# A change to a kernel

A Trainium2 kernel in Tile. Each change is traced through the code before it is run; then its result is given, and at the end why.

## The inputs

From the reference program:

~~~python
D_MODEL = 1024
BATCH = 1
SEQ = 2048
DEPTH = 1
CHUNK = 64
LRU_WIDTH = 512
LRU_HEADS = 8
LRU_HEAD_DIM = LRU_WIDTH // LRU_HEADS
LRU_CONV_WIDTH = 4
LRU_C = 8.0
GMLP_WIDTH = 512
GMLP_GROUPS = 4
GMLP_GROUP_DIM = GMLP_WIDTH // GMLP_GROUPS
GMLP_BLOCK = 128
MIX_WIDTH = LRU_WIDTH + GMLP_WIDTH
IN_COLS = 2 * LRU_WIDTH + 2 * GMLP_WIDTH
D_FF = 3 * D_MODEL
FFN_CONV_WIDTH = 3
N_MOD = 6
EPS = 1e-6
kernel_name = "hybrid_rglru_gmlp_convffn_block"
_first_inputs = setup_inputs
_narrow_inputs = setup_inputs
~~~

The reference program's inputs, by name, type and shape:

~~~text
x: float32 [1, 2048, 1024]
c: float32 [1, 1024]
w_ada: float32 [1, 1024, 6144]
b_ada: float32 [1, 6144]
g_mix_pre: float32 [1, 1024]
g_mix_post: float32 [1, 1024]
w_in: float32 [1, 1024, 2048]
conv_w: float32 [1, 4, 512]
conv_b: float32 [1, 512]
w_rgate: float32 [1, 8, 64, 64]
b_rgate: float32 [1, 8, 64]
w_igate: float32 [1, 8, 64, 64]
b_igate: float32 [1, 8, 64]
lru_a: float32 [1, 512]
v_norm_g: float32 [1, 512]
v_norm_b: float32 [1, 512]
w_spatial: float32 [1, 4, 128, 128]
b_spatial: float32 [1, 4, 128]
g_lru_out: float32 [1, 512]
g_gmlp_out: float32 [1, 512]
w_out: float32 [1, 1024, 1024]
g_ffn_pre: float32 [1, 1024]
g_ffn_post: float32 [1, 1024]
w_up: float32 [1, 1024, 6144]
ffn_conv_w: float32 [1, 3, 6144]
ffn_conv_b: float32 [1, 6144]
w_down: float32 [1, 3072, 1024]
~~~

## The kernel

This version passes the check below. Parts that the changes do not touch are left out, as marked.

~~~python
from contextlib import ExitStack
import numpy as np
import concourse.bass as bass
import concourse.tile as tile
from concourse import mybir
from concourse._compat import with_exitstack
from concourse.masks import make_identity
F32 = mybir.dt.float32
F32R = mybir.dt.float32r
AF = mybir.ActivationFunctionType
ALU = mybir.AluOpType
P = 128
D = 1024
SEQ = 2048
ND = D // P
TC = 512
NC = SEQ // TC
FT = 1024
NFC = SEQ // FT
NF = 24
GROUPS = [(0, 1), (1, 1), (2, 2), (4, 2), (6, 1), (7, 1)]
EPS = 1e-6
_COLS = [("c", 8), ("b_ada", 48), ("g_mix_pre", 8), ("g_mix_post", 8), ("conv_w", 16), ("conv_b", 4),
         ("b_rgate", 4), ("b_igate", 4), ("lru_a", 4), ("g_lru_out", 4), ("g_gmlp_out", 4),
         ("g_ffn_pre", 8), ("g_ffn_post", 8), ("ffn_conv_w", 144), ("ffn_conv_b", 48), ("v_norm_g", 4)]
_OFF = {}
# ... lines 27 to 30 left out
NCOL = _n
@with_exitstack
def block_kernel(ctx: ExitStack, tc: tile.TileContext, xt, cols, rows, wada, wada_r, win_k, win_s, win_v, wgate, wsp, wout, wup, wdown, out):
    nc = tc.nc
    const = ctx.enter_context(tc.tile_pool(name="const", bufs=1))
    tp = hp = ctx.enter_context(tc.tile_pool(name="tp", bufs=36))
    wp = ctx.enter_context(tc.tile_pool(name="wp", bufs=8))
    rw = ctx.enter_context(tc.tile_pool(name="rw", bufs=4))
    lp = ctx.enter_context(tc.tile_pool(name="lp", bufs=3))
    rp = ctx.enter_context(tc.tile_pool(name="rp", bufs=6))
    sp = ctx.enter_context(tc.tile_pool(name="sp", bufs=1))
    mixer_ps = ExitStack()
    ps = mixer_ps.enter_context(tc.tile_pool(name="ps", bufs=4, space=bass.MemoryType.PSUM))
    dram = ctx.enter_context(tc.tile_pool(name="dram", bufs=1, space=bass.MemoryType.DRAM))
    vec, act, pool, pe, sync = nc.vector, nc.scalar, nc.gpsimd, nc.tensor, nc.sync
    def t4(name):
        return tp.tile([P, 2, 512], F32, tag="t4", name=name)
    def y4(name):
        return tp.tile([P, 2, 512], F32R, tag="t4", name=name)
    def h4(name):
        return hp.tile([P, 2, 512], F32R, tag="t4", name=name)
    def psum(name):
        return ps.tile([P, 2, 512], F32, tag="ps", name=name)
    banks = []
    def bank(name):
        return banks[0].tile([P, 512], F32, tag="pf", name=name) if banks else psum(name)[:, 0]
    def bc2(ap):
        return ap.unsqueeze(1).broadcast_to([P, 2, 512])
    def ks(ts, k):
        return ts[k // 2][:, k % 2]
    bg = []
    def tick():
        for g in list(bg):
            try:
                next(g)
            except StopIteration:
                bg.remove(g)
    def drain(*gens):
        for g in gens or list(bg):
            for _ in g:
                pass
            if g in bg:
                bg.remove(g)
    def start(*gens):
        bg.extend(gens)
        return gens
    def wait(n):
        for _ in range(n):
            yield
    prm = const.tile([P, NCOL], F32, name="prm")
    sync.dma_start(out=prm, in_=cols)
    def col(name, j=0):
        o = _OFF[name] + j
        return prm[:, o:o + 1]
    def colr(name, j, n):
        o = _OFF[name] + j
        return prm[:, o:o + n]
    onesf = tp.tile([P, P], F32, tag="t4", name="onesf")
    vec.memset(onesf, 1.0 / D)
    onesD = const.tile([P, P], F32R, name="onesD")
    vec.tensor_copy(out=onesD, in_=onesf)
    ident = const.tile([P, P], F32, name="ident")
    make_identity(nc, ident)
    one = const.tile([P, 1], F32, name="one")
    vec.memset(one, 1.0)
    epst = const.tile([P, 1], F32, name="epst")
    vec.memset(epst, EPS)
    mhalf = const.tile([P, 4], F32, name="mhalf")
    pool.memset(mhalf, -0.5)
    x2d = dram.tile([NFC, P, ND, FT], F32, name="x2d")
    gd = dram.tile([NFC, P, NF, FT], F32, name="gd")
    o2d = dram.tile([2, P, 4, 2, 512], F32, name="o2d")
    def split(hi, lo, src, eng, leng=None):
        if eng == "act":
            act.copy(out=hi, in_=src)
        elif eng == "pool":
            pool.tensor_scalar(out=hi, in0=src, scalar1=1.0, scalar2=0.0, op0=ALU.mult, op1=ALU.add)
        else:
            vec.tensor_copy(out=hi, in_=src)
        (leng or vec).tensor_tensor(out=lo, in0=src, in1=hi.bitcast(F32), op=ALU.subtract)
    def weight(src, shape, name, eng="act", leng=None, mk=None, ahead=200, mkraw=None):
        with tc.high_priority(offset=ahead):
            raw = mkraw(f"{name}_r") if mkraw else rw.tile(shape, F32, tag="wraw", name=f"{name}_r")
            sync.dma_start(out=raw, in_=src)
            if mk is None:
                hi = wp.tile(shape, F32R, tag="w", name=f"{name}_h")
                lo = wp.tile(shape, F32R, tag="w", name=f"{name}_l")
            else:
                hi, lo = mk(shape, f"{name}_h"), mk(shape, f"{name}_l")
            split(hi, lo, raw, eng, leng)
        return hi, lo
    kept = {}
    def weight_once(key, src, shape, name, leng):
        if key in kept:
            with tc.high_priority(offset=200):
                hi = wp.tile(shape, F32R, tag="w", name=f"{name}_h")
                lo = wp.tile(shape, F32R, tag="w", name=f"{name}_l")
# ... lines 128 to 131 left out
        kept[key] = [dram.tile(shape, F32, name=f"kept_{key[0]}{key[1]}_{q}") for q in range(2)]
# ... lines 133 to 135 left out
    def h_like(shape, name):
        return hp.tile(shape, F32R, tag="t4", name=name)
    def mm3(out, w, m, first, last):
        (wh, wl), (mh, ml) = w, m
        pe.matmul(out=out, lhsT=wh, rhs=mh, start=first, stop=False)
        pe.matmul(out=out, lhsT=wh, rhs=ml, start=False, stop=False)
        pe.matmul(out=out, lhsT=wl, rhs=mh, start=False, stop=last)
    def mm3x2(outs, w, ms, first, last):
        (wh, wl) = w
        for o, (mh, ml) in zip(outs, ms):
            pe.matmul(out=o, lhsT=wh, rhs=mh, start=first, stop=False)
            pe.matmul(out=o, lhsT=wh, rhs=ml, start=False, stop=False)
        for o, (mh, ml) in zip(outs, ms):
            pe.matmul(out=o, lhsT=wl, rhs=mh, start=False, stop=last)
    def rms_split(ssum, name, n=512):
        with tc.high_priority(offset=100):
            shl = y4(f"{name}_hl")
            split(shl[:, 0, :n], shl[:, 1, :n], ssum, "dve")
        return shl
    def rms_bcast(shl, scale, name, tag="r2", bufs=2, n=512):
        pt = bank(f"{name}_m")
        for q in range(2):
            pe.matmul(out=pt[:, :n], lhsT=onesD, rhs=shl[:, q, :n], start=(q == 0), stop=(q == 1))
        r = rp.tile([P, 512], F32, tag="r", name=f"{name}_r")
        with tc.high_priority(offset=100):
            act.activation(out=r[:, :n], in_=pt[:, :n], func=AF.Sqrt, scale=scale, bias=epst)
            vec.reciprocal(out=r[:, :n], in_=r[:, :n])
        return r
    class SumSq:
        def __init__(self, name, eng=None):
            self.acc, self.name, self.n, self.eng = None, name, 0, eng or pool
        def add(self, t):
            s = t4(f"{self.name}_s{self.n}")
            self.n += 1
            act.activation(out=s, in_=t, func=AF.Square)
            if self.acc is None:
                self.acc = s
            else:
                self.eng.tensor_tensor(out=self.acc, in0=self.acc, in1=s, op=ALU.add)
        def done(self):
            a = self.acc
            vec.tensor_tensor(out=a[:, 0], in0=a[:, 0], in1=a[:, 1], op=ALU.add)
            return rms_split(a[:, 0], self.name)
    def load_x(src, c, j, name, mk=None):
        x = mk(f"{name}_{j}") if mk else lp.tile([P, 2, 512], F32, tag="ld", name=f"{name}_{j}")
        sync.dma_start(out=x, in_=src[c // 2, :, 2 * j:2 * j + 2, (c % 2) * 512:(c % 2) * 512 + 512])
        return x
    rx = {}
    h = {}
    def x_rms(c, late=2):
        q = SumSq(f"n{c}")
        for j in range(4):
            q.add(load_x(xt, c, j, f"xq{c}"))
            yield
        yield
        hl = q.done()
        yield from wait(late)
        rx[c] = rms_bcast(hl, 1.0, f"n{c}", "rr", 4)
    def build_h(src, c, hl, s, sh, name):
        hi, lo = hl
        r = rx[c]
        for j in range(4):
            x = load_x(src, c, j, name)
            hi.append(h4(f"{name}hi{j}"))
            lo.append(h4(f"{name}lo{j}"))
            for b in range(2):
                d = 2 * j + b
                vec.scalar_tensor_tensor(out=x[:, b], in0=x[:, b], scalar=s[:, d:d + 1], in1=r, op0=ALU.mult, op1=ALU.mult)
                act.activation(out=hi[j][:, b], in_=x[:, b], func=AF.Identity, bias=sh[:, d:d + 1])
            for b in range(2):
                d = 2 * j + b
                vec.scalar_tensor_tensor(out=lo[j][:, b], in0=x[:, b], scalar=sh[:, d:d + 1], in1=hi[j][:, b].bitcast(F32), op0=ALU.add, op1=ALU.subtract)
            yield
    cact = const.tile([P, 8], F32, name="cact")
    act.activation(out=cact, in_=colr("c", 0, 8), func=AF.Silu)
    modc = const.tile([P, 48], F32, name="modc")
    modv = modc.rearrange("p (m k) -> p m k", k=8)
    bav = colr("b_ada", 0, 48).rearrange("p (m k) -> p m k", k=8)
    def ada_task(m, pause=0):
        acc = tp.tile([P, 8, P], F32, tag="t4", name=f"ada_m{m}")
        flat = acc.rearrange("p k c -> p (k c)")
        for kt in range(8):
            w = lp.tile([P, 8 * P], F32, tag="ld", name=f"wada_{m}_{kt}")
            sync.dma_start(out=w, in_=wada_r[m - 2, kt])
            if kt == 0:
                vec.tensor_scalar(out=flat, in0=w, scalar1=cact[:, 0:1], scalar2=None, op0=ALU.mult)
            else:
                vec.scalar_tensor_tensor(out=flat, in0=w, scalar=cact[:, kt:kt + 1], in1=flat, op0=ALU.mult, op1=ALU.add)
            yield from wait(1 + pause)
        yield from wait(5)
        o = modv[:, m]
        for q in range(2):
            pt = bank(f"adaps_m{m}_{q}").rearrange("p (b c) -> p b c", c=P)
            for kb in range(4):
                pe.transpose(out=pt[:, kb], in_=acc[:, 4 * q + kb], identity=ident)
            vec.tensor_reduce(out=o[:, 4 * q:4 * q + 4], in_=pt, axis=mybir.AxisListType.X, op=ALU.add)
        vec.tensor_tensor(out=o, in0=o, in1=bav[:, m], op=ALU.add)
    sm = const.tile([P, 8], F32, name="sm")
    shm = modc[:, 0:8]
    gm = const.tile([P, 8], F32, name="gm")
    sf = const.tile([P, 8], F32, name="sf")
    shf = modc[:, 24:32]
    gf = const.tile([P, 8], F32, name="gf")
    tails = const.tile([P, NC, 4, 3], F32, name="tails")
    hlast = const.tile([P, NC, 4], F32, name="hlast")
    m8sp = const.tile([P, 4], F32, name="m8sp")
    p4sp = const.tile([P, 4], F32, name="p4sp")
    def softplus():
        la = colr("lru_a", 0, 4)
        e1, e2, e3, e4, spl = [const.tile([P, 4], F32, name=f"spt{i}") for i in range(5)]
        vec.scalar_tensor_tensor(out=e1, in0=la, scalar=-1.0, in1=la, op0=ALU.mult, op1=ALU.max)
        act.activation(out=e2, in_=e1, func=AF.Exp, scale=-1.0)
        vec.tensor_scalar(out=e3, in0=e2, scalar1=2.0, scalar2=None, op0=ALU.add)
        vec.reciprocal(out=e3, in_=e3)
        vec.tensor_tensor(out=e2, in0=e2, in1=e3, op=ALU.mult)
        vec.tensor_tensor(out=e3, in0=e2, in1=e2, op=ALU.mult)
        nt = 9
        vec.tensor_scalar(out=e4, in0=e3, scalar1=1.0 / (2 * nt + 1), scalar2=1.0 / (2 * nt - 1), op0=ALU.mult, op1=ALU.add)
        for n in range(nt - 2, -1, -1):
            vec.tensor_tensor(out=e4, in0=e4, in1=e3, op=ALU.mult)
            vec.tensor_scalar(out=e4, in0=e4, scalar1=1.0 / (2 * n + 1), scalar2=None, op0=ALU.add)
        vec.tensor_tensor(out=e4, in0=e4, in1=e2, op=ALU.mult)
        vec.tensor_scalar(out=e1, in0=la, scalar1=-1.0, scalar2=0.0, op0=ALU.mult, op1=ALU.max)
        vec.scalar_tensor_tensor(out=spl, in0=e4, scalar=2.0, in1=e1, op0=ALU.mult, op1=ALU.add)
        vec.tensor_scalar(out=m8sp, in0=spl, scalar1=-8.0, scalar2=None, op0=ALU.mult)
        vec.tensor_scalar(out=p4sp, in0=spl, scalar1=4.0, scalar2=None, op0=ALU.mult)
    cm = {}
    def mixer_consts():
        graw = lp.tile([P, 8, P], F32, tag="ld", name="graw")
        sync.dma_start(out=graw, in_=wgate)
        ghi = tp.tile([P, 8, P], F32R, tag="t4", name="ghi")
        glo = tp.tile([P, 8, P], F32R, tag="t4", name="glo")
        split(ghi, glo, graw, "pool")
        vb = lp.tile([P, 2, 512], F32, tag="ld", name="vb")
        sync.dma_start(out=vb, in_=rows.partition_broadcast(P))
        bw = t4("bw")
        sync.dma_start(out=bw[:, 1], in_=wsp)
        wsT = bw[:, 1].rearrange("p (g i) -> p g i", i=P)
        vec.memset(wsT[64:P, :, 0:64], 0.0)
        pt = psum("bsp")
        for g in range(4):
            pe.matmul(out=pt[:, 0, g * P:(g + 1) * P], lhsT=vb[:, 0, g * P:(g + 1) * P], rhs=wsT[:, g], start=True, stop=True)
        vec.tensor_tensor(out=bw[:, 0], in0=pt[:, 0], in1=vb[:, 1], op=ALU.add)
        cm.update(ghi=ghi, glo=glo, bsp=bw[:, 0], wsT=wsT)
    Y, HU = {}, {}
    last = {}
    def zmm(c, out, w, k):
        hi, lo = h[c]
        mm3(out, (w[0][:, k], w[1][:, k]), (ks(hi, k), ks(lo, k)), k == 0, k == 7)
    def zblock(c, b, out):
        w = weight_once(("s", b), win_s[b], [P, 8, P], f"win{c}_{b}", pool if b % 2 else vec)
        for k in range(8):
            zmm(c, out, w, k)
    def lru_conv(c, blk, pb, ab):
        w = [col("conv_w", t * 4 + blk) for t in range(4)]
        act.activation(out=ab, in_=pb, func=AF.Identity, scale=w[3], bias=col("conv_b", blk))
        for t, s in ((2, 1), (1, 2), (0, 3)):
            vec.scalar_tensor_tensor(out=ab[:, s:], in0=pb[:, :512 - s], scalar=w[t], in1=ab[:, s:], op0=ALU.mult, op1=ALU.add)
        if c < NC - 1:
            vec.tensor_copy(out=tails[:, c, blk], in_=pb[:, 509:512])
        if c > 0:
            tl = tails[:, c - 1, blk]
            for t, s in ((2, 1), (1, 2), (0, 3)):
                vec.scalar_tensor_tensor(out=ab[:, :s], in0=tl[:, 3 - s:], scalar=w[t], in1=ab[:, :s], op0=ALU.mult, op1=ALU.add)
# ... lines 300 to 313 left out
    def lru_scan(c):
        H = HU[c][0]
# ... lines 316 to 335 left out
    def lru_gate_out(c, j, pt):
        g = t4(f"gg{c}_{j}")
        last["gelu"] = act.activation(out=g, in_=pt, func=AF.Gelu_apprx_tanh)
        return g
    def v_proj(c):
# ... lines 341 to 354 left out
        V = []
# ... lines 356 to 360 left out
    def v_norm(c, V):
        st = sp.tile([P, 4, 6], F32, tag="bst", name=f"bst{c}")
        ag = sp.tile([P, 4, 2], F32, tag="bag", name=f"bag{c}")
        rv = sp.tile([P, 4], F32, tag="rv", name=f"rv{c}")
# ... lines 365 to 367 left out
        vec.tensor_scalar(out=rv, in0=ag[:, :, 1], scalar1=EPS, scalar2=None, op0=ALU.add)
        pool.tensor_tensor(out=rv, in0=rv, in1=mhalf, op=ALU.pow)
        nm = sp.tile([P, 4], F32, tag="nm", name=f"nm{c}")
        vec.scalar_tensor_tensor(out=nm, in0=ag[:, :, 0], scalar=-1.0, in1=rv, op0=ALU.mult, op1=ALU.mult)
# ... lines 372 to 389 left out
    def mixer_z(c, first=None):
        gates = []
        if first is None:
            A = []
            for j in range(2):
                pt = psum(f"lx{c}_{j}")
                a = t4(f"xc{c}_{j}")
                for b in range(2):
                    zblock(c, 2 * j + b, pt[:, b])
                    if b:
                        for e in range(2):
                            lru_conv(c, 2 * j + e, pt[:, e], a[:, e])
                    tick()
                A.append(a)
                gates.append(lru_gates(c, j, a))
                next(gates[j])
            G = []
        else:
            A, G = first
            for j in range(2):
                gates.append(lru_gates(c, j, A[j]))
                next(gates[j])
        V = v_proj(c)
        for j in range(len(G), 2):
            pt = psum(f"lg{c}_{j}")
            for b in range(2):
                zblock(c, 4 + 2 * j + b, pt[:, b])
                tick()
            G.append(lru_gate_out(c, j, pt))
        for g in gates:
            for _ in g:
                pass
        with tc.issue_after(last["gate"].ins):
            v_norm(c, V)
        lru_scan(c)
        U = HU[c][1]
        for j in range(2):
            pool.tensor_tensor(out=HU[c][0][j], in0=HU[c][0][j], in1=G[j], op=ALU.mult)
        for j in range(2):
            pt = psum(f"u{c}_{j}")
            for b in range(2):
                zblock(c, 8 + 2 * j + b, pt[:, b])
                tick()
            u = t4(f"uu{c}_{j}")
            act.activation(out=u, in_=pt, func=AF.Gelu_apprx_tanh)
            U.append(u)
        spatial(c, V, U)
    def norm_scale(c, late=2):
        qs = []
        for tiles, name in zip(HU[c], (f"rl{c}", f"rg{c}")):
            qs.append(SumSq(name))
            for t in tiles:
                qs[-1].add(t)
            yield
        hls = [q.done() for q in qs]
        yield from wait(late)
        rs = [rms_bcast(hl, 2.0, f"r{n}{c}") for n, hl in zip("lg", hls)]
        yield
        for tiles, gname, r in zip(HU[c], ("g_lru_out", "g_gmlp_out"), rs):
            for j in range(2):
# ... lines 450 to 452 left out
                yield
    def norm_split(c):
        Y[c] = []
        mk = y4 if c == NC - 1 else h4
        for tiles, name in zip(HU[c], (f"rl{c}", f"rg{c}")):
            for j in range(2):
                yt = mk(f"{name}h{j}"), mk(f"{name}l{j}")
                split(yt[0], yt[1], tiles[j], "act")
                Y[c].append(yt)
                yield
    def mixer_norm(c, late=2):
        yield from norm_scale(c, late)
        yield from norm_split(c)
    def mixer_out(c, late=False):
        Yt = Y[c]
        O = []
        q = SumSq(f"rp{c}")
        for j in range(4):
            pt = psum(f"o{c}_{j}")
            for b in range(2):
                wh, wl = weight_once(("o", 2 * j + b), wout[2 * j + b], [P, 8, P], f"wout{c}_{j}_{b}", pool if b else vec)
                for k in range(8):
                    mm3(pt[:, b], (wh[:, k], wl[:, k]), (Yt[k // 2][0][:, k % 2], Yt[k // 2][1][:, k % 2]), k == 0, k == 7)
                tick()
            o = t4(f"oo{c}_{j}")
            act.copy(out=o, in_=pt)
            q.add(o)
            if late:
                sync.dma_start(out=o2d[c - 2, :, j], in_=o)
            else:
                O.append(o)
        return O, q
    rlate = {}
    def late_rms(c, q):
        hl = q.done()
        yield
        rlate[c] = rms_bcast(hl, 1.0, f"rp{c}")
    def late_post(c):
        r = rlate[c]
        q = SumSq(f"rq{c}")
        for j in range(4):
            x = load_x(xt, c, j, f"xr{c}")
            o = t4(f"ol{c}_{j}")
            sync.dma_start(out=o, in_=o2d[c - 2, :, j])
            for b in range(2):
                vec.scalar_tensor_tensor(out=o[:, b], in0=o[:, b], scalar=gm[:, 2 * j + b:2 * j + b + 1], in1=r, op0=ALU.mult, op1=ALU.mult)
            vec.tensor_tensor(out=o, in0=o, in1=x, op=ALU.add)
            sync.dma_start(out=x2d[c // 2, :, 2 * j:2 * j + 2, (c % 2) * 512:(c % 2) * 512 + 512], in_=o)
            q.add(o)
            yield
        hl = q.done()
        yield
        rq[c] = hl
    rq = {}
    def mixer_post(c, O, q):
        yield
        hl = q.done()
        yield from wait(2)
        r = rms_bcast(hl, 1.0, f"rp{c}")
        q = SumSq(f"rq{c}")
        for j in range(4):
            x = load_x(xt, c, j, f"xr{c}")
            for b in range(2):
                o = O[j][:, b]
                vec.scalar_tensor_tensor(out=o, in0=o, scalar=gm[:, 2 * j + b:2 * j + b + 1], in1=r, op0=ALU.mult, op1=ALU.mult)
            pool.tensor_tensor(out=O[j], in0=O[j], in1=x, op=ALU.add)
            sync.dma_start(out=x2d[c // 2, :, 2 * j:2 * j + 2, (c % 2) * 512:(c % 2) * 512 + 512], in_=O[j])
            q.add(O[j])
            yield
        yield
        hl = q.done()
        yield from wait(6)
        rx[c] = rms_bcast(hl, 1.0, f"rq{c}", "rr", 4)
    def h_task(c, rms=True):
        if rms:
            yield from x_rms(c)
            yield
        h[c] = ([], [])
        yield from build_h(xt, c, h[c], sm, shm, f"x{c}")
    wk, adat, acc0, adap = {}, {}, {}, {}
    def first_ada(kb, n):
        adat[kb] = []
        o = sum(2 * m for k, m in GROUPS if k < kb)
        for q in range(2 * n):
            t = t4(f"ada{kb}_{q}")
            sync.dma_start(out=t, in_=wada[o + q].rearrange("p (a c) -> p a c", a=2))
            t = t.rearrange("p a c -> p (a c)").rearrange("p (t c) -> p t c", c=256 * n)
            adat[kb] += [t[:, i] for i in range(4 // n)]
    def first_acc(kb, n, kts):
        for kt in kts:
            w = adat[kb][kt]
            if kb not in acc0:
                acc0[kb] = t4(f"acc0_{kb}")[:, 0, :256 * n]
                vec.tensor_scalar(out=acc0[kb], in0=w, scalar1=cact[:, kt:kt + 1], scalar2=None, op0=ALU.mult)
            else:
                vec.scalar_tensor_tensor(out=acc0[kb], in0=w, scalar=cact[:, kt:kt + 1], in1=acc0[kb], op0=ALU.mult, op1=ALU.add)
    def first_pe(kb, kts):
        adap[kb] = psum(f"adap{kb}")
        for kt in kts:
            for m in range(2):
                pe.matmul(out=adap[kb][:, m, 0:1], lhsT=adat[kb][kt][:, m * P:(m + 1) * P], rhs=cact[:, kt:kt + 1], start=(kt == kts[0]), stop=False)
        for m in range(2):
            pe.matmul(out=adap[kb][:, m, 0:1], lhsT=acc0[kb][:, m * P:(m + 1) * P], rhs=one, start=False, stop=True)
    def first_tr(kb, n):
        adap[kb] = psum(f"adap{kb}")
        for i in range(2 * n):
            last["tr"] = pe.transpose(out=adap[kb][:, 0, i * P:(i + 1) * P], in_=acc0[kb][:, i * P:(i + 1) * P], identity=ident)
    def first_mod(kb, n, half):
        o, bias = modv[:, 0:2, kb:kb + n], bav[:, 0:2, kb:kb + n]
        if half:
            vec.tensor_tensor(out=o, in0=adap[kb][:, :, 0:1], in1=bias, op=ALU.add)
        else:
            vec.tensor_reduce(out=o, in_=adap[kb][:, 0, 0:256 * n].rearrange("p (m k c) -> p m k c", k=n, c=P), axis=mybir.AxisListType.X, op=ALU.add)
            vec.tensor_tensor(out=o, in0=o, in1=bias, op=ALU.add)
        vec.scalar_tensor_tensor(out=sm[:, kb:kb + n], in0=modc[:, 8 + kb:8 + kb + n], scalar=1.0, in1=colr("g_mix_pre", kb, n), op0=ALU.add, op1=ALU.mult)
    def first_w(kb):
        raw = t4(f"wk{kb}_r").rearrange("p a c -> p (a c)")[:, :6 * P].rearrange("p (b c) -> p b c", c=P)
        sync.dma_start(out=raw, in_=win_k[kb])
        wk[kb] = [raw]
    def first_wsplit(kb):
        w = [wp.tile([P, 8, P], F32R, tag="w", name=f"wk{kb}_{t}")[:, :6] for t in ("whi", "wlo")]
        split(*w, wk[kb][0], "act", pool)
        wk[kb] = w
    def first_xr(kb, eng):
        x = ks(x0, kb)
        eng.tensor_tensor(out=x, in0=x, in1=rx[0], op=ALU.mult)
    def first_h(kb):
        if kb % 2 == 0:
            hi.append(h4(f"x0hi{kb}"))
            lo.append(h4(f"x0lo{kb}"))
        x = ks(x0, kb)
        act.activation(out=x, in_=x, func=AF.Identity, scale=sm[:, kb:kb + 1], bias=shm[:, kb:kb + 1])
        act.copy(out=ks(hi, kb), in_=x)
    def first_lo(kb):
        vec.tensor_tensor(out=ks(lo, kb), in0=ks(x0, kb), in1=ks(hi, kb).bitcast(F32), op=ALU.subtract)
    def first_z(kb, bs):
        for b in bs:
            w = wk[kb]
            mm3(fp[b // 2][:, b % 2], (w[0][:, b], w[1][:, b]), (ks(hi, kb), ks(lo, kb)), kb == 0, kb == 7)
    def first_z_after(kb):
        with tc.issue_after(last["tr"].ins):
            first_z(kb, range(6))
    def ahead(f, *a):
        with tc.high_priority(offset=40):
            f(*a)
# ... lines 598 to 608 left out
    for j, x in enumerate(x0):
        sq.append(hp.tile([P, 2, 512], F32, tag="t4", name=f"n0_s{j}"))
        act.activation(out=sq[j], in_=x, func=AF.Square)
    vec.tensor_tensor(out=sq[1], in0=sq[1], in1=sq[0], op=ALU.add)
    vec.tensor_tensor(out=sq[1], in0=sq[1], in1=sq[2], op=ALU.add)
    vec.tensor_tensor(out=sq[3][:, 0], in0=sq[3][:, 0], in1=sq[3][:, 1], op=ALU.add)
# ... lines 615 to 617 left out
    rx[0] = rp.tile([P, 512], F32, tag="r", name="n0_r")
    act.activation(out=rx[0], in_=n0[:, 0], func=AF.Sqrt, scale=1.0, bias=epst)
    vec.reciprocal(out=rx[0], in_=rx[0])
# ... lines 621 to 646 left out
    ahead(first_tr, 2, 2)
    ahead(first_mod, 2, 2, False)
    first_z_after(1)
    ahead(first_wsplit, 2)
# ... lines 651 to 655 left out
    first_z(2, range(6))
    ahead(first_xr, 4, pool)
    ahead(first_xr, 5, pool)
    ahead(first_lo, 3)
    ahead(first_acc, 4, 2, range(2, 8))
    ahead(first_tr, 4, 2)
    ahead(first_mod, 4, 2, False)
    first_z_after(3)
    ahead(first_wsplit, 4)
# ... lines 665 to 669 left out
    first_z(4, range(6))
    ahead(first_xr, 6, pool)
    ahead(first_xr, 7, pool)
    ahead(first_lo, 5)
    ahead(first_acc, 6, 1, range(3, 8))
    ahead(first_tr, 6, 1)
    ahead(first_mod, 6, 1, False)
    first_z_after(5)
    ahead(first_wsplit, 6)
# ... lines 679 to 682 left out
    ahead(first_tr, 7, 1)
    ahead(first_mod, 7, 1, False)
    first_z_after(6)
    ahead(first_wsplit, 7)
# ... lines 687 to 692 left out
    for j in range(2):
        a = t4(f"xc0_{j}")
        for b in range(2):
            lru_conv(0, 2 * j + b, fp[j][:, b], a[:, b])
        A0.append(a)
    G0 = [lru_gate_out(0, 0, fp[2])]
    ht = start(h_task(1))
    for _ in range(2):
        tick()
    m2, = start(ada_task(2, 2))
    mixer_z(0, (A0, G0))
    drain(*ht)
    for c in range(1, NC):
        nt = start(mixer_norm(0) if c == 1 else norm_split(c - 1))
        xr = start(x_rms(c + 1, 8)) if c + 1 < NC else ()
        mixer_z(c)
        drain(*xr, *nt)
        if c == 1:
            m3, = start(ada_task(3, 1))
        if c == 2:
            m4, = start(ada_task(4, 1))
        if c + 1 < NC:
            ht = start(h_task(c + 1, False), norm_scale(c, 3))
            O, q = mixer_out(c - 1)
            drain(*ht)
            if c == 1:
                drain(m2)
                vec.tensor_tensor(out=gm, in0=modc[:, 16:24], in1=colr("g_mix_post", 0, 8), op=ALU.mult)
            start(mixer_post(c - 1, O, q))
    drain()
    vec.scalar_tensor_tensor(out=sf, in0=modc[:, 32:40], scalar=1.0, in1=colr("g_ffn_pre", 0, 8), op0=ALU.add, op1=ALU.mult)
    H2 = {}
    PLAIN = 2
    hs = dram.tile([NFC, 2, 4, P, 2, 512], F32, name="hs")
    wkd = dram.tile([NF, 7, P, 2, 4, P], F32, name="wkd")
    def put(C, i, o, x):
        hl = h4(f"h{o}_{C}{i}h"), h4(f"h{o}_{C}{i}l")
        split(hl[0], hl[1], x, "act")
        H2.setdefault(C, {}).setdefault(o, [None, None])[i] = hl
    def normed(C, t, j, name):
        x = load_x(x2d, 2 * C + t, j, name)
        for b in range(2):
            d = 2 * j + b
            vec.scalar_tensor_tensor(out=x[:, b], in0=x[:, b], scalar=sf[:, d:d + 1], in1=rx[2 * C + t], op0=ALU.mult, op1=ALU.mult)
            act.activation(out=x[:, b], in_=x[:, b], func=AF.Identity, bias=shf[:, d:d + 1])
        return x
    def h2_plain(C, i):
        for q, (o, t, j) in enumerate((("11", 0, i), ("12", 0, i + 2), ("21", 1, i), ("22", 1, i + 2))):
            x = normed(C, t, j, f"xf{C}{i}{o}")
            put(C, i, o, x)
            act.dma_start(out=hs[C, i, q], in_=x)
            yield
    def h2_sums(C, i, get, plain=()):
        a21 = get(1, i, "21")
        a22 = get(1, i + 2, "22")
        if plain:
            put(C, i, "22", a22)
        yield
        vec.tensor_tensor(out=a22, in0=a22, in1=a21, op=ALU.add)
        put(C, i, "s1", a22)
        yield
        a11 = get(0, i, "11")
        if plain:
            put(C, i, "11", a11)
        yield
        vec.tensor_tensor(out=a22, in0=a22, in1=a11, op=ALU.subtract)
        put(C, i, "s2", a22)
        yield
        vec.tensor_tensor(out=a11, in0=a11, in1=a21, op=ALU.subtract)
        put(C, i, "s3", a11)
        yield
        a12 = get(0, i + 2, "12")
        if plain:
            put(C, i, "12", a12)
        yield
        vec.tensor_tensor(out=a12, in0=a12, in1=a22, op=ALU.subtract)
        put(C, i, "s4", a12)
    def from_store(C, i):
        def get(t, j, o):
            x = lp.tile([P, 2, 512], F32, tag="ld", name=f"hs{C}{i}{o}")
            sync.dma_start(out=x, in_=hs[C, i, ("11", "12", "21", "22").index(o)])
            return x
        return get
    def from_x2(C, i):
        return lambda t, j, o: normed(C, t, j, f"xf{C}{i}{o}")
    ftails = const.tile([P, 2 * NF, 2], F32, name="ftails")
    def f_tile(name):
        return tp.tile([P, FT], F32, tag="t4", name=name)
    def e_tile(name):
        return rp.tile([P, 512], F32, tag="r", name=name)
    def piece(src, name):
        t = wp.tile([P, 2, 4, P], F32R, tag="w", name=name)
        split(t[:, 0], t[:, 1], src, "act")
        return t
    def conv(C, blk, R):
        a = f_tile(f"a{C}_{blk}")
        w = [col("ffn_conv_w", t * 48 + blk) for t in range(3)]
        act.activation(out=a, in_=R, func=AF.Identity, scale=w[2], bias=col("ffn_conv_b", blk))
        for t, s in ((1, 1), (0, 2)):
            vec.scalar_tensor_tensor(out=a[:, s:], in0=R[:, :FT - s], scalar=w[t], in1=a[:, s:], op0=ALU.mult, op1=ALU.add)
        if C == 0:
            act.copy(out=ftails[:, blk], in_=R[:, FT - 2:FT])
        else:
            for t, s in ((1, 1), (0, 2)):
                vec.scalar_tensor_tensor(out=a[:, :s], in0=ftails[:, blk, 2 - s:], scalar=w[t], in1=a[:, :s], op0=ALU.mult, op1=ALU.add)
        return a
    def raw_up(C, f):
        wg, wv = [rw.tile([P, 8, P], F32, tag="wraw", name=f"wu{q}{C}_{f}") for q in "gv"]
        sync.dma_start(out=wg, in_=wup[f])
        sync.dma_start(out=wv, in_=wup[NF + f])
        return wg[:, :4], wg[:, 4:], wv[:, :4], wv[:, 4:]
    PIECES = ("11", "t1", "t2", "21", "22", "t3", "t4")
    def up_weights(C, f):
        n = f"{C}_{f}"
        w = {}
        if C == 1 and f >= PLAIN:
            with tc.high_priority(offset=200):
                for q, k in enumerate(PIECES):
                    if q % 3 == 2:
                        w[k] = rw.tile([P, 2, 4, P], F32R, tag="wraw", name=f"wr{k}_{n}")
                    else:
                        w[k] = wp.tile([P, 2, 4, P], F32R, tag="w", name=f"w{k}_{n}")
                    sync.dma_start(out=w[k].bitcast(F32), in_=wkd[f, q])
            return w
        with tc.high_priority(offset=200):
            b11, b21, b12, b22 = raw_up(C, f)
            t = lp.tile([P, 2, 4, P], F32, tag="ld", name=f"wt{n}")
            t2, t1 = t[:, 0], t[:, 1]
            w["11"] = piece(b11, f"w11_{n}")
            pool.tensor_tensor(out=t1, in0=b12, in1=b11, op=ALU.subtract)
            w["t1"] = piece(t1, f"wt1_{n}")
            pool.tensor_tensor(out=t2, in0=b22, in1=t1, op=ALU.subtract)
            w["t2"] = piece(t2, f"wt2_{n}")
            w["21"] = piece(b21, f"w21_{n}")
            pool.tensor_tensor(out=b12, in0=b22, in1=b12, op=ALU.subtract)
            w["22"] = piece(b22, f"w22_{n}")
            w["t3"] = piece(b12, f"wt3_{n}")
            pool.tensor_tensor(out=t2, in0=b21, in1=t2, op=ALU.subtract)
            w["t4"] = piece(t2, f"wt4_{n}")
        if C == 0:
            for q, k in enumerate(PIECES):
                sync.dma_start(out=wkd[f, q], in_=w[k].bitcast(F32))
        return w
    def prod(C, pt, a, w, first=True, last=True, more=False):
        for k in range(4):
            hi, lo = H2[C][a][k // 2]
            wh, wl, mh, ml = w[:, 0, k], w[:, 1, k], hi[:, k % 2], lo[:, k % 2]
            pe.matmul(out=pt, lhsT=wh, rhs=mh, start=first and not more and k == 0, stop=False, skip_group_check=more)
            pe.matmul(out=pt, lhsT=wh, rhs=ml, start=False, stop=False, skip_group_check=more)
            pe.matmul(out=pt, lhsT=wl, rhs=mh, start=False, stop=last and k == 3, skip_group_check=more)
    def gated(C, f, v, g):
        act.activation(out=g, in_=g, func=AF.Gelu_apprx_tanh)
        vec.tensor_tensor(out=g, in0=g, in1=v, op=ALU.mult)
        sync.dma_start(out=gd[C, :, f], in_=g)
    def up_plain(C, f):
        n = f"{C}_{f}"
        with tc.high_priority(offset=200):
            b11, b21, b12, b22 = raw_up(C, f)
            w = {k: piece(b, f"w{k}_{n}") for k, b in (("12", b12), ("22", b22), ("11", b11), ("21", b21))}
        R = []
        for c in "21":
            r = f_tile(f"R{c}{n}")
            for t in range(2):
                pt = bank(f"up{c}{t}{n}")
                prod(C, pt, f"{t + 1}1", w["1" + c], last=False)
                prod(C, pt, f"{t + 1}2", w["2" + c], first=False)
                act.copy(out=r[:, 512 * t:512 * t + 512], in_=pt)
            R.append(conv(C, NF * (c == "2") + f, r))
            tick()
        gated(C, f, *R)
    def up_pair(C, f):
        n = f"{C}_{f}"
        w = up_weights(C, f)
        pa = bank(f"upa{n}")
        prod(C, pa, "11", w["11"])
        m1 = e_tile(f"m1{n}")
        act.copy(out=m1, in_=pa)
        pc = bank(f"upc{n}")
        prod(C, pc, "s1", w["t1"])
        m5 = e_tile(f"m5{n}")
        act.copy(out=m5, in_=pc)
        yield
        prod(C, pa, "s2", w["t2"], more=True)
        x0 = e_tile(f"x0{n}")
        act.copy(out=x0, in_=pa)
        Rg, Rv = f_tile(f"Rg{n}"), f_tile(f"Rv{n}")
        pb = bank(f"upb{n}")
        prod(C, pb, "12", w["21"])
        vec.tensor_tensor(out=Rg[:, :512], in0=pb, in1=m1, op=ALU.add)
        prod(C, pc, "s4", w["22"], more=True)
        vec.tensor_tensor(out=Rv[:, :512], in0=pc, in1=x0, op=ALU.add)
        prod(C, pa, "s3", w["t3"], more=True)
        vec.tensor_tensor(out=Rv[:, 512:], in0=pa, in1=m5, op=ALU.add)
        v = conv(C, NF + f, Rv)
        yield
        prod(C, pa, "22", w["t4"], more=True)
        act.copy(out=Rg[:, 512:], in_=pa)
        g = conv(C, f, Rg)
        gated(C, f, v, g)
    def up_phase(C, f0, on=lambda f: None):
        before = None
        for f in range(f0, NF):
            on(f)
            g = up_pair(C, f)
            next(g)
            if before:
                drain(before)
            next(g)
            before = g
            tick()
        drain(before)
    done = []
    def down(C, t):
        n = f"{C}{t}"
        sl = slice(512 * t, 512 * t + 512)
        pts = {}
        G, W = {}, {}
        def operands(f):
            if f % 2 == 0:
                with tc.high_priority(offset=150):
                    raw = rw.tile([P, 2, 512], F32, tag="wraw", name=f"gr{n}_{f}")
                    sync.dma_start(out=raw, in_=gd[C, :, f:f + 2, sl])
                    hl = [wp.tile([P, 2, 512], F32R, tag="w", name=f"g{q}{n}_{f}") for q in "hl"]
                    split(hl[0], hl[1], raw, "act")
                for b in range(2):
                    G[f + b] = hl[0][:, b], hl[1][:, b]
            W[f] = weight(wdown[f], [P, 8, P], f"wd{n}_{f}", ahead=150)
        def mm(f, d):
            if d not in pts:
                pts[d] = bank(f"dn{n}_{d}")
            wh, wl = W[f]
            mm3(pts[d], (wh[:, d], wl[:, d]), G[f], f == 0, f == NF - 1)
        O, acc = [], []
        end = C == NFC - 1 and t == 1
        def evict(d):
            if d % 2 == 0:
                O.append(t4(f"fo{n}_{d}"))
            acc.append(e_tile(f"fs{n}_{d}"))
            act.activation(out=acc[-1], in_=pts[d], func=AF.Square)
            o = O[-1][:, d % 2]
            if end and d % 2:
                vec.tensor_copy(out=o, in_=pts[d])
            else:
                act.copy(out=o, in_=pts[d])
            if d:
                vec.tensor_tensor(out=acc[0], in0=acc[0], in1=acc[-1], op=ALU.add)
        for f in range(2):
            operands(f)
            for d in range(7):
                mm(f, d)
            tick()
        while done:
            drain(done.pop(0))
        for f in range(2):
            mm(f, 7)
        for f in range(2, NF - 2):
            operands(f)
            for d in range(8):
                mm(f, d)
            tick()
        for f in range(NF - 2, NF):
            operands(f)
        for d in range(8):
            for f in range(NF - 2, NF):
                mm(f, d)
            evict(d)
            tick()
        hl = rms_split(acc[0], f"fr{n}")
        if end:
            copied = sync.dma_start(out=out[C, :, :, sl], in_=x2d[C, :, :, sl])
        def final():
            r = rms_bcast(hl, 1.0, f"fr{n}")
            yield
            for j in range(4):
                if not end:
                    xr = lp.tile([P, 2, 512], F32, tag="ld", name=f"fx{n}_{j}")
                    sync.dma_start(out=xr, in_=x2d[C, :, 2 * j:2 * j + 2, sl])
                for b in range(2):
                    o = O[j][:, b]
                    vec.scalar_tensor_tensor(out=o, in0=o, scalar=gf[:, 2 * j + b:2 * j + b + 1], in1=r, op0=ALU.mult, op1=ALU.mult)
                if end:
                    add = pool.dma_start(out=out[C, :, 2 * j:2 * j + 2, sl], in_=O[j], accum_op=ALU.add)
                    tc.add_manual_dep(add.ins, copied.ins.name, mybir.DependencyInfo(mybir.DependencyClass.Sync, mybir.DependencyReason.DATA), reason="residual in place")
                    continue
                vec.tensor_tensor(out=O[j], in0=O[j], in1=xr, op=ALU.add)
                sync.dma_start(out=out[C, :, 2 * j:2 * j + 2, sl], in_=O[j])
                yield
        done.append(final())
    def late_chunks():
        yield from late_rms(NC - 1, q3)
        for c in (NC - 2, NC - 1):
            yield
            yield from late_post(c)
            yield
            rx[c] = rms_bcast(rq[c], 1.0, f"rq{c}")
    nt = start(mixer_norm(NC - 1, 2))
    for _ in range(2):
        tick()
    nt += start(h2_plain(0, 0))
    O, q = mixer_out(NC - 2, True)
    drain(*nt)
    lt = start(late_rms(NC - 2, q))
    nt = start(h2_plain(0, 1), h2_sums(0, 0, from_store(0, 0)))
    O, q3 = mixer_out(NC - 1, True)
    drain(*lt, *nt)
    mixer_ps.close()
    banks.append(ctx.enter_context(tc.tile_pool(name="pf", bufs=8, space=bass.MemoryType.PSUM)))
    st = start(h2_sums(0, 1, from_store(0, 1)))
    for f in range(PLAIN):
        for _ in range(2):
            tick()
        up_plain(0, f)
    drain(*st)
    up_phase(0, PLAIN, lambda f: start(late_chunks()) if f == PLAIN + 1 else None)
    drain()
    for t in range(2):
        start(h2_sums(1, t, from_x2(1, t), True), *(() if t else (ada_task(5, 1),)))
        down(0, t)
        drain()
        if t == 0:
            vec.tensor_tensor(out=gf, in0=modc[:, 40:48], in1=colr("g_ffn_post", 0, 8), op=ALU.mult)
    up_phase(1, 0, lambda f: [drain(done.pop(0)) for _ in done[:]] if f == 1 else None)
    for t in range(2):
        down(1, t)
    for g in done:
        drain(g)
_OUTS = [((NFC, P, ND, FT), "float32")]
def _layout(i):
    a = {k: np.asarray(v) for k, v in i.items()}
    x = a["x"][0]
    r = {}
    r["xt"] = x.reshape(NFC, FT, ND, P).transpose(0, 3, 2, 1)
    def cc(v):
        return np.asarray(v).reshape(-1, P).T
    parts = {"c": a["c"][0]}
    for k, _ in _COLS[1:]:
        parts[k] = a[k][0].reshape(-1)
    r["cols"] = np.concatenate([cc(parts[k]) for k, _ in _COLS], axis=1)
    r["rows"] = np.stack([a["v_norm_b"][0], a["b_spatial"][0].reshape(-1)], axis=0)
    w = a["w_ada"][0].reshape(8, P, 6, 8, P)
    first = []
    for kb, n in GROUPS:
        t = w[:, :, 0:2, kb:kb + n].transpose(1, 0, 2, 3, 4).reshape(P, 2 * n, 1024)
        first += [t[:, q] for q in range(2 * n)]
    first = np.stack(first, axis=0)
    rest = w[:, :, 2:].reshape(8, P, 4, D).transpose(2, 0, 1, 3)
    r["wada"] = first
# ... lines 1040 to 1044 left out
    g = np.zeros((2, 4, 2, 64, 2, 64), np.float32)
    for q, k in enumerate(("w_rgate", "w_igate")):
        wg = a[k][0].reshape(4, 2, 64, 64)
        for s in range(2):
# ... lines 1049 to 1052 left out
    r["wup"] = a["w_up"][0].reshape(8, P, 48, P).transpose(2, 1, 0, 3)
    r["wdown"] = a["w_down"][0].reshape(NF, P, ND, P)
    return {k: np.ascontiguousarray(v) for k, v in r.items()}
_ARGS = ["xt", "cols", "rows", "wada", "wada_r", "win_k", "win_s", "win_v", "wgate", "wsp", "wout", "wup", "wdown"]
def kernel(**inputs):
    import concourse.bacc as _bacc
    import concourse.tile as _tile
    from concourse import mybir as _mybir
    from concourse.bass_utils import run_bass_kernel_spmd as _run
    nc = _bacc.Bacc("TRN2", target_bir_lowering=False, num_devices=1, dynamic_dma_scratch_size=2048)
    lay = _layout(inputs)
    arrays, args = {}, []
    for name in _ARGS:
        a = lay[name]
        arrays[f"in_{name}_dram"] = a
        args.append(nc.dram_tensor(f"in_{name}_dram", a.shape, _mybir.dt.from_np(a.dtype), kind="ExternalInput").ap())
    for i, (shape, dtype) in enumerate(_OUTS):
        dt = _mybir.dt.from_np(np.dtype(dtype))
        args.append(nc.dram_tensor(f"out_{i}_dram", shape, dt, kind="ExternalOutput").ap())
    with _tile.TileContext(nc, schedule_with_timeline_sim=True) as tc:
        block_kernel(tc, *args)
    r = _run(nc, [arrays], core_ids=[0])
# ... lines 1075 to 1077 left out
~~~

## The check

Each version is built for the chip and then run in the instruction-level simulator with its race detector on. The run must end, and the outputs must be finite and agree with the reference within bounds. A version can fail by a data race, a semaphore race, a deadlock, NaN or inf, wrong values, a read of memory that it has not written, or a refusal by the build. The simulator fills memory that was never written with NaN and refuses most reads of bytes that still belong to an earlier tile. Tile gives a tile its slot at its first write; tiles of one tag take their slots in the order in which the code first writes them, while other ready work may be reordered; a deadlock over slots is found when the kernel is built.

## Change 1, to the kernel above

~~~diff
--- before.py
+++ after.py
@@ -224,11 +224,15 @@
             yield from wait(1 + pause)
         yield from wait(5)
         o = modv[:, m]
-        for q in range(2):
-            pt = bank(f"adaps_m{m}_{q}").rearrange("p (b c) -> p b c", c=P)
-            for kb in range(4):
-                pe.transpose(out=pt[:, kb], in_=acc[:, 4 * q + kb], identity=ident)
-            vec.tensor_reduce(out=o[:, 4 * q:4 * q + 4], in_=pt, axis=mybir.AxisListType.X, op=ALU.add)
+        if banks:
+            pts = [bank(f"adaps_m{m}_{q}").rearrange("p (b c) -> p b c", c=P) for q in range(2)]
+        else:
+            pts = [psum(f"adaps_m{m}").rearrange("p q (b c) -> p (q b) c", c=P)]
+        n = 8 // len(pts)
+        for kb in range(8):
+            pe.transpose(out=pts[kb // n][:, kb % n], in_=acc[:, kb], identity=ident)
+        for q, pt in enumerate(pts):
+            vec.tensor_reduce(out=o[:, n * q:n * q + n], in_=pt, axis=mybir.AxisListType.X, op=ALU.add)
         vec.tensor_tensor(out=o, in0=o, in1=bav[:, m], op=ALU.add)
     sm = const.tile([P, 8], F32, name="sm")
     shm = modc[:, 0:8]
@@ -475,7 +479,8 @@
                     mm3(pt[:, b], (wh[:, k], wl[:, k]), (Yt[k // 2][0][:, k % 2], Yt[k // 2][1][:, k % 2]), k == 0, k == 7)
                 tick()
             o = t4(f"oo{c}_{j}")
-            act.copy(out=o, in_=pt)
+            with tc.high_priority(offset=60 if late else 0):
+                act.copy(out=o, in_=pt)
             q.add(o)
             if late:
                 sync.dma_start(out=o2d[c - 2, :, j], in_=o)
@@ -703,7 +708,7 @@
     mixer_z(0, (A0, G0))
     drain(*ht)
     for c in range(1, NC):
-        nt = start(mixer_norm(0) if c == 1 else norm_split(c - 1))
+        nt = start(mixer_norm(0, 4) if c == 1 else norm_split(c - 1))
         xr = start(x_rms(c + 1, 8)) if c + 1 < NC else ()
         mixer_z(c)
         drain(*xr, *nt)
@@ -747,6 +752,8 @@
         a22 = get(1, i + 2, "22")
         if plain:
             put(C, i, "22", a22)
+        else:
+            a12 = get(0, i + 2, "12", True)
         yield
         vec.tensor_tensor(out=a22, in0=a22, in1=a21, op=ALU.add)
         put(C, i, "s1", a22)
@@ -761,15 +768,16 @@
         vec.tensor_tensor(out=a11, in0=a11, in1=a21, op=ALU.subtract)
         put(C, i, "s3", a11)
         yield
-        a12 = get(0, i + 2, "12")
         if plain:
+            a12 = get(0, i + 2, "12")
             put(C, i, "12", a12)
-        yield
+            yield
         vec.tensor_tensor(out=a12, in0=a12, in1=a22, op=ALU.subtract)
         put(C, i, "s4", a12)
     def from_store(C, i):
-        def get(t, j, o):
-            x = lp.tile([P, 2, 512], F32, tag="ld", name=f"hs{C}{i}{o}")
+        def get(t, j, o, other=False):
+            n = f"hs{C}{i}{o}"
+            x = t4(n) if other else lp.tile([P, 2, 512], F32, tag="ld", name=n)
             sync.dma_start(out=x, in_=hs[C, i, ("11", "12", "21", "22").index(o)])
             return x
         return get
@@ -816,19 +824,17 @@
             return w
         with tc.high_priority(offset=200):
             b11, b21, b12, b22 = raw_up(C, f)
-            t = lp.tile([P, 2, 4, P], F32, tag="ld", name=f"wt{n}")
-            t2, t1 = t[:, 0], t[:, 1]
             w["11"] = piece(b11, f"w11_{n}")
-            pool.tensor_tensor(out=t1, in0=b12, in1=b11, op=ALU.subtract)
-            w["t1"] = piece(t1, f"wt1_{n}")
-            pool.tensor_tensor(out=t2, in0=b22, in1=t1, op=ALU.subtract)
-            w["t2"] = piece(t2, f"wt2_{n}")
+            pool.tensor_tensor(out=b11, in0=b12, in1=b11, op=ALU.subtract)
+            w["t1"] = piece(b11, f"wt1_{n}")
+            pool.tensor_tensor(out=b12, in0=b22, in1=b12, op=ALU.subtract)
             w["21"] = piece(b21, f"w21_{n}")
-            pool.tensor_tensor(out=b12, in0=b22, in1=b12, op=ALU.subtract)
+            pool.tensor_tensor(out=b11, in0=b22, in1=b11, op=ALU.subtract)
+            w["t2"] = piece(b11, f"wt2_{n}")
             w["22"] = piece(b22, f"w22_{n}")
             w["t3"] = piece(b12, f"wt3_{n}")
-            pool.tensor_tensor(out=t2, in0=b21, in1=t2, op=ALU.subtract)
-            w["t4"] = piece(t2, f"wt4_{n}")
+            pool.tensor_tensor(out=b21, in0=b21, in1=b11, op=ALU.subtract)
+            w["t4"] = piece(b21, f"wt4_{n}")
         if C == 0:
             for q, k in enumerate(PIECES):
                 sync.dma_start(out=wkd[f, q], in_=w[k].bitcast(F32))
@@ -902,28 +908,34 @@
             tick()
         drain(before)
     done = []
+    od = dram.tile([P, ND, 512], F32, name="od")
     def down(C, t):
         n = f"{C}{t}"
         sl = slice(512 * t, 512 * t + 512)
         pts = {}
         G, W = {}, {}
+        end = C == NFC - 1 and t == 1
+        by_dram = C == 0 and t == 1
+        last_f = 4 if end else 2
         def operands(f):
             if f % 2 == 0:
                 with tc.high_priority(offset=150):
                     raw = rw.tile([P, 2, 512], F32, tag="wraw", name=f"gr{n}_{f}")
                     sync.dma_start(out=raw, in_=gd[C, :, f:f + 2, sl])
-                    hl = [wp.tile([P, 2, 512], F32R, tag="w", name=f"g{q}{n}_{f}") for q in "hl"]
+                    if f >= NF - last_f and end:
+                        hl = [h4(f"g{q}{n}_{f}") for q in "hl"]
+                    else:
+                        hl = [wp.tile([P, 2, 512], F32R, tag="w", name=f"g{q}{n}_{f}") for q in "hl"]
                     split(hl[0], hl[1], raw, "act")
                 for b in range(2):
                     G[f + b] = hl[0][:, b], hl[1][:, b]
-            W[f] = weight(wdown[f], [P, 8, P], f"wd{n}_{f}", ahead=150)
+            W[f] = weight(wdown[f], [P, 8, P], f"wd{n}_{f}", ahead=150, mk=h_like if f >= NF - last_f and end else None)
         def mm(f, d):
             if d not in pts:
                 pts[d] = bank(f"dn{n}_{d}")
             wh, wl = W[f]
             mm3(pts[d], (wh[:, d], wl[:, d]), G[f], f == 0, f == NF - 1)
         O, acc = [], []
-        end = C == NFC - 1 and t == 1
         def evict(d):
             if d % 2 == 0:
                 O.append(t4(f"fo{n}_{d}"))
@@ -936,6 +948,8 @@
                 act.copy(out=o, in_=pts[d])
             if d:
                 vec.tensor_tensor(out=acc[0], in0=acc[0], in1=acc[-1], op=ALU.add)
+            if by_dram and d % 2:
+                sync.dma_start(out=od[:, d - 1:d + 1], in_=O[-1])
         for f in range(2):
             operands(f)
             for d in range(7):
@@ -945,32 +959,41 @@
             drain(done.pop(0))
         for f in range(2):
             mm(f, 7)
-        for f in range(2, NF - 2):
+        for f in range(2, NF - last_f):
             operands(f)
             for d in range(8):
                 mm(f, d)
             tick()
-        for f in range(NF - 2, NF):
+        for f in range(NF - last_f, NF):
             operands(f)
         for d in range(8):
-            for f in range(NF - 2, NF):
+            for f in range(NF - last_f, NF):
                 mm(f, d)
             evict(d)
             tick()
         hl = rms_split(acc[0], f"fr{n}")
         if end:
-            copied = sync.dma_start(out=out[C, :, :, sl], in_=x2d[C, :, :, sl])
+            copied = sync.dma_start(out=out[C, :, :4, sl], in_=x2d[C, :, :4, sl])
+            X = []
+            for j in range(2):
+                X.append(t4(f"fx{n}_{j}"))
+                sync.dma_start(out=X[j], in_=x2d[C, :, 4 + 2 * j:6 + 2 * j, sl])
         def final():
             r = rms_bcast(hl, 1.0, f"fr{n}")
             yield
             for j in range(4):
-                if not end:
+                if by_dram:
+                    O[j] = t4(f"fo{n}_{j}")
+                    sync.dma_start(out=O[j], in_=od[:, 2 * j:2 * j + 2])
+                if end and j > 1:
+                    xr = X[j - 2]
+                elif not end:
                     xr = lp.tile([P, 2, 512], F32, tag="ld", name=f"fx{n}_{j}")
                     sync.dma_start(out=xr, in_=x2d[C, :, 2 * j:2 * j + 2, sl])
                 for b in range(2):
                     o = O[j][:, b]
                     vec.scalar_tensor_tensor(out=o, in0=o, scalar=gf[:, 2 * j + b:2 * j + b + 1], in1=r, op0=ALU.mult, op1=ALU.mult)
-                if end:
+                if end and j < 2:
                     add = pool.dma_start(out=out[C, :, 2 * j:2 * j + 2, sl], in_=O[j], accum_op=ALU.add)
                     tc.add_manual_dep(add.ins, copied.ins.name, mybir.DependencyInfo(mybir.DependencyClass.Sync, mybir.DependencyReason.DATA), reason="residual in place")
                     continue
@@ -1011,7 +1034,8 @@
         drain()
         if t == 0:
             vec.tensor_tensor(out=gf, in0=modc[:, 40:48], in1=colr("g_ffn_post", 0, 8), op=ALU.mult)
-    up_phase(1, 0, lambda f: [drain(done.pop(0)) for _ in done[:]] if f == 1 else None)
+    up_phase(1, 0, lambda f: start(done.pop(0)) if f == 3 else None)
+    drain()
     for t in range(2):
         down(1, t)
     for g in done:
~~~

### Trace

1. The hunks in order.
- a. `ada_task`: eight transposes first, then the reduces. The mixer phase uses one `ps` tile over both banks; the FFN phase uses two `pf` banks.
- b. `mixer_out`: priority on `act.copy` when `late`.
- c. `mixer_norm(0, 4)`: two more yields.
- d. `h2_sums` and `from_store`: the non-plain path loads `a12` early into a `t4` tile.
- e. `up_weights`: the `ld` scratch tile goes; the subtractions run in place on the two `wraw` tiles.
- f. `down`: new DRAM tile `od`, flags `by_dram` and `last_f`; for `end`, the last four f take `t4` slots.
- g. `final`: reload from `od`; for `end`, the residual is half by DMA accumulate, half through `X`.
- h. `up_phase(1, 0, ...)`: `final` of (0,1) becomes a background task at f == 3, then `drain()`.

The lines of lru_gates, lru_scan, spatial, v_proj, v_norm, norm_scale and weight_once are partly left out, so the mixer's slot counts cannot be formed.

2. Hunk a, indices. Without `banks`: `len(pts)` = 1, n = 8. The view `p (q b) c` of [P,2,512] is [P,8,128]. kb 0-3 land in bank 0, kb 4-7 in bank 1, each 512 B inside one bank. One reduce reads [P,8,128] into `o[:, 0:8]`. VectorE may read PSUM, and the Trainium skill (Advanced Engine Details and Errata) states that one instruction can read several banks on trn2. With `banks`: n = 4; kb 5 goes to `pts[1][:, 1]`; q = 1 writes `o[:, 4:8]`. All eight columns get written before `in1=bav[:, m]`.

3. Hunk a, PSUM slots. The mixer path now takes one `ps` tile, not two. In the FFN phase `ada_task(5, 1)` yields 8×2 + 5 = 21 times, so its transposes come at next number 22. `down(0, 0)` ticks 2 + 20 = 22 times by f = 21, so they are written while all 8 `pts` hold the 8 `pf` slots. Does TensorE deadlock there? The `ps` slots free only after the f = 22, 23 matmuls and `evict`. The base code took one bank at the same tick, with `last_f` = 2 unchanged for (0,0). That build resolves it because those matmuls are not first writes of the tag and may be scheduled ahead. New order: both `pts` banks get first writes back to back. They need two freed banks, which evict(0) and evict(1) supply without needing the ada reduce. `gf` is read only in `final`, later. No cycle.

4. Hunk e, values. Originals B11, B12, B21, B22.
- `w["11"]` = B11.
- b11 ← B12 − B11 = t1, matching the old `t1`.
- b12 ← B22 − B12, the old t3 source.
- `w["21"]` = B21, split before b21 is overwritten.
- `in0=b22, in1=b11` gives B22 − t1 = t2.
- `w["22"]` = B22; `w["t3"]` from b12.
- b21 ← B21 − t2 = t4.

All seven agree. Does the write to b11 outrun the reads in `piece` (ScalarE copy, VectorE subtract)? They are accesses to one tile and Tile tracks write-after-read. b12 is overwritten after t1 has read it, in program order, on the same partitions.

5. Hunk e, `w` slots. First-write order is 11, t1, 21, t2, 22, t3, t4 over 8 slots. `up_pair` consumes 11, t1, t2, 21, 22, t3, and t4 only after the next pair's first stage. Steady state: t4(f−1) is live while pair f needs 11, t1, then after the drain of `before` the rest. Seven plus one is 8, which fits whatever the inner order. For C = 1, f = 0 and 1 use this path too; f ≥ 2 reads `wkd`, written by name `w[k]` in `PIECES` order, unchanged.

6. Hunk d. `plain=()` goes only with `from_store`, whose `get` accepts `other`. `from_x2` is always called with `True` and takes the three-argument path. `hs[C, i, 1]` is written by `h2_plain(0, i)`. For i = 0 it was drained earlier. For i = 1 `h2_sums(0, 1)` starts after `drain(*lt, *nt)`. `a12` is untouched until `in1=a22` holds s2, as before. `ld` use falls to 3 tiles (a21, a22, a11) of 3 slots.

7. Hunk d, `t4` pressure. `a12` holds one more `t4` slot from the first step to s4. For i = 0 during `mixer_out(3)`: Y[3] 8, plain H2 16, s1-s3 6, `a12` 1, then s4 2, plus `o`, the SumSq accumulator and a square, 3. That is 36 at the worst point against `bufs=36`. With one fewer yield, s4 is put at next 6, tick 6 (j = 2, b = 1). Live then: Y 8, plain tiles of i = 0 (8) and i = 1 (8), sums 8, `a12`, acc = 34 when s4's lo is written; `a12` is then released. `o` and `s` make 35. `bw`, `ghi`, `glo` and HU are finished after `spatial(3)` and `norm_split`. `late_rms(2)` ends within two ticks. Tight, but it fits on the printed lines.

8. Hunks f, g for (0,1). `od[:, d-1:d+1]` is written at d = 1, 3, 5, 7, covering 0..7; `final` reads `od[:, 2j:2j+2]` under the same name. The O tiles now free after the DMA. During `down(0,1)`, H2[1] grows to 32 tiles; `final(0,0)` drains at f = 2 and frees its O. Evict needs 1-2 slots at a time, then `hl` 1: 33 held. The base held 32 + 4 + 1 against 36 only through release order, so this eases the count.

9. Hunk h. `up_pair` takes Rg, Rv, a_v, and a_g one pair later. For f = 0..2 `hl` stays live: 33, leaving 3. Order of first writes: Rg(f), Rv(f), v(f), then in the next pair's drain g(f). At g(f): Rg, v, g are live, Rv freed after conv: 3. Then Rg(f+1) follows, with Rg(f) and v(f) released. Stage two holds Rg, Rv, v = 3 once g(f) is stored. That fits exactly. At the tick of f = 3 `rms_bcast` frees `hl`. At the ticks of f = 4..7 one `O[j]` is loaded with Rg and v live: 32 + 2 + 1 = 35, and it is released after its store. `r` holds one of 6 `r` slots across pairs: m1, m5, x0 plus the next m1, m5; m1 and m5 of f are freed in stage two, so the peak is about 4. `ld` is free for `xr` since hunk e and f ≥ 2. `done` is empty afterwards.

10. `end` path. Main loop f = 2..19; operands for 20..23 use `t4`: G 2×2 + W 4×2 = 12 tiles, with O 4, `hl`, X 2: 19, and H2[1] is dead. `h_like` gets [P,8,128] float32r, 4 KiB, the tag size. `start` at f = 0 and `stop` at f = 23 hold per bank. `copied` covers d 0..3, which j = 0, 1 accumulate onto under the manual dependency. j = 2, 3 use `X[0]` = d 4:6 and `X[1]` = d 6:8 and store disjoint `out` slices.

11. Hunks b, c change timing only; the longer wait keeps two `hl` tiles two ticks more in `mixer_z(1)`, whose count is unseen.

12. No value or ordering fault appears. The riskiest access is `t4` allocation in `up_phase(1, ...)` with `hl` held to f == 3 (exactly 36), closed by `sync.dma_start(out=od[:, d - 1:d + 1], in_=O[-1])` freeing O. A slot deadlock is the residual risk; a pass is forecast.

Verdict before the run: it passes the check (chance of passing: 66 in 100).

### Result

The version passed the check. It also gave the right result on a Trainium2 chip.

## Why change 1 passed

A near version deadlocked:

~~~text
DeadlockException: Deadlock detected!
Tile xf0112_3_4530 (needed by I-4531, InstDMACopy from kernel.py::181) is waiting for a slot of tag 'ld' of pool 'lp' (bufs=3); all of that tag's slots are held by hs0011_4492, hs0021_4488, hs0022_4490.
Tile w11_0_2_5083 (needed by I-5084, InstTensorCopy from kernel.py::105) is waiting for a slot of tag 'w' of pool 'wp' (bufs=8); all of that tag's slots are held by w11_0_0_4804, w11_0_1_4954, w12_0_0_4798, w12_0_1_4948, w21_0_0_4807, w21_0_1_4957, w22_0_0_4801, w22_0_1_4951.
[cut]
~~~

From that version to this one:

~~~diff
--- before.py
+++ after.py
@@ -754,5 +754,4 @@
             put(C, i, "22", a22)
         else:
-            a11 = get(0, i, "11")
             a12 = get(0, i + 2, "12", True)
         yield
@@ -760,8 +759,8 @@
         put(C, i, "s1", a22)
         yield
+        a11 = get(0, i, "11")
         if plain:
-            a11 = get(0, i, "11")
             put(C, i, "11", a11)
-            yield
+        yield
         vec.tensor_tensor(out=a22, in0=a22, in1=a11, op=ALU.subtract)
         put(C, i, "s2", a22)
~~~

The tight place is tag `ld` (`bufs=3`) during `start(h2_plain(0, 1), h2_sums(0, 0, from_store(0, 0)))`, where both tasks draw on it. The rule comes from the check's description and the message, not a skill page: a slot is held until the tile's last access, and tiles of one tag are first written in code order.

The near version loads `a11` in the first step, so `hs0021`, `hs0022` and `hs0011` hold all three slots when tick 2 asks for `xf0112_3` (I-4531). The message does not name the rest of the cycle; likely it is this. `put(C, i, "s1", a22)` first-writes `t4` tiles after those of `h2_plain`'s "12" put, which need `xf0112_3`. The subtraction `in0=a22, in1=a11` waits for that s1 split, and all three releases lie behind it. The wait of `w11_0_2` likely follows: each of its eight pieces is read by a product of `up_plain` that needs that "12" operand or one loaded after it.

Here `a11 = get(0, i, "11")` stands after the s1 step, and the early `a12` goes to `t4(n)`. One slot rotates through `xf0111_1`, `xf0112_3`, `xf0121_1`, then `a11`. At tick 4 `xf0122_3` meets three held slots, but `a21` is freed by `in0=a11, in1=a21`, which needs only the s1 split already written and the s2 subtraction, so it can run ahead. The kernel before the change was protected by the same placement of `a11`.

The trace in hindsight. The pass was forecast with the wrong riskiest place. Steps 4, 8 and 10 closed values and `od`. Step 6 passed the real risk, counting three `ld` tiles and omitting the four of `h2_plain(0, 1)`.

False: step 8, "H2[1] grows to 32 tiles": `h2_sums` never puts "21", so 7×2×2 = 28; "33 held" is 29; the base held 33, not "32 + 4 + 1". Step 9: "33, leaving 3" is 29, leaving 7, so "fits exactly" is false too; "35" is 31. Step 12: "exactly 36" is 32. Step 3: "The `ps` slots" are `pf`, and "took one bank" is two: the base loop over `q` wrote two banks at that tick, one after the other.

Step 3 guessed at the builder; steps 7 and 11 rested on left-out lines. The result settles those slot doubts.

To carry over. When a load is moved earlier in a task that runs interleaved with another, count every tile of that tag from all interleaved tasks tick by tick. Where the slots fill, check that some holder's last read does not wait on a first write of another tag queued behind the waiting tile.
